# A change to a kernel

A Trainium2 kernel in Tile. Each change is traced through the code before it is run; then its result is given, and at the end why.

## The inputs

From the reference program:

~~~python
D_MODEL = 1024
BATCH = 1
SEQ = 1024
DEPTH = 2
CTX_LEN = 256
GRID_W = 64
EPS = 1e-6
FOURIER_GROUPS = 4
FOURIER_GD = 64
FOURIER_W = FOURIER_GROUPS * FOURIER_GD
ATT_HEADS = 8
ATT_KV_HEADS = 2
ATT_GROUP = ATT_HEADS // ATT_KV_HEADS
HEAD_DIM = 64
ATT_W = ATT_HEADS * HEAD_DIM
ATT_KV_W = ATT_KV_HEADS * HEAD_DIM
HG_HEADS = 4
HG_DK = 64
HG_DV = 64
HG_W = HG_HEADS * HG_DK
MIX_W = FOURIER_W + ATT_W + HG_W
OFF_FOURIER = 0
OFF_Q = OFF_FOURIER + FOURIER_W
OFF_K = OFF_Q + ATT_W
OFF_V = OFF_K + ATT_KV_W
OFF_FF = OFF_V + ATT_KV_W
OFF_FB = OFF_FF + HG_W
OFF_I = OFF_FB + HG_W
OFF_HQ = OFF_I + HG_W
OFF_G = OFF_HQ + HG_W
PROJ_W = OFF_G + HG_W
D_FF = -(-8 * D_MODEL // (3 * 256)) * 256
ROPE_THETA = 10000.0
Q_BLOCK = 128
HG_CHUNK = 64
kernel_name = "hybrid_fourier_gqa_hgrn2_dit_prefix"
_drawn_inputs = setup_inputs
def setup_inputs(seed: int = 0) -> dict:
    key = jax.random.key(seed)
    ks = jax.random.split(key, 18)
    nrm = jax.random.normal
    f32 = jnp.float32
    return {
        "x": nrm(ks[0], (BATCH, SEQ, D_MODEL), f32),
        "c": nrm(ks[1], (BATCH, D_MODEL), f32),
        "ctx": nrm(ks[2], (BATCH, CTX_LEN, D_MODEL), f32),
        "c_ctx": nrm(ks[3], (D_MODEL,), f32),
        "w_ada": nrm(ks[4], (DEPTH, D_MODEL, 6 * D_MODEL), f32) * D_MODEL ** -0.5,
        "b_ada": nrm(ks[5], (DEPTH, 6 * D_MODEL), f32) * 0.02,
        "w_in": nrm(ks[6], (DEPTH, D_MODEL, PROJ_W), f32) * D_MODEL ** -0.5,
        "w_four": nrm(ks[7], (DEPTH, FOURIER_W, FOURIER_W), f32) * FOURIER_W ** -0.5,
        "q_norm": 1.0 + 0.02 * nrm(ks[8], (DEPTH, HEAD_DIM), f32),
        "k_norm": 1.0 + 0.02 * nrm(ks[9], (DEPTH, HEAD_DIM), f32),
        "hg_lb_logits": 0.5 * nrm(ks[10], (2, DEPTH, HG_W), f32),
        "hg_norm": 1.0 + 0.02 * nrm(ks[11], (DEPTH, HG_DV), f32),
        "w_out": nrm(ks[12], (DEPTH, MIX_W, D_MODEL), f32) * MIX_W ** -0.5,
        "w_gate": nrm(ks[13], (DEPTH, D_MODEL, D_FF), f32) * D_MODEL ** -0.5,
        "w_up": nrm(ks[14], (DEPTH, D_MODEL, D_FF), f32) * D_MODEL ** -0.5,
        "w_down": nrm(ks[15], (DEPTH, D_FF, D_MODEL), f32) * D_FF ** -0.5,
        "final_norm": 1.0 + 0.02 * nrm(ks[16], (D_MODEL,), f32),
    }
def setup_inputs(seed=0):
    import zlib
    import numpy as np
    out = dict(_drawn_inputs(seed))
    spreads = {}
    factors = {'ctx': 3.187, 'q_norm': 8.0, 'k_norm': 8.0, 'hg_norm': 8.0, 'final_norm': 2.841}
    for name, (base, spread) in spreads.items():
        noise = np.random.default_rng([zlib.crc32(name.encode()), seed]).standard_normal(out[name].shape)
        drawn = base * np.exp(spread * noise) if base else spread * noise
        out[name] = __import__('jax').numpy.asarray(drawn.astype(out[name].dtype))
    for name, factor in factors.items():
        out[name] = (out[name] * factor).astype(out[name].dtype)
    return out
~~~

## The kernel

This version passes the check below. Parts that the changes do not touch are left out, as marked.

~~~python
import itertools
from contextlib import ExitStack
import numpy as np
import concourse.bass as bass
import concourse.tile as tile
from concourse import mybir
from concourse._compat import with_exitstack
F32 = mybir.dt.float32
F32R = mybir.dt.float32r
U8 = mybir.dt.uint8
AF = mybir.ActivationFunctionType
ALU = mybir.AluOpType
AX = mybir.AxisListType
PSUM = bass.MemoryType.PSUM
P = 128
D = 1024
KD = 8
S = 1024
CTX = 256
T = S + CTX
DEPTH = 2
DFF = 2816
NFF = DFF // P
EPS = 1e-6
OFF_Q, OFF_K, OFF_V, OFF_FF, OFF_FB, OFF_I, OFF_HQ, OFF_G = 256, 768, 896, 1024, 1280, 1536, 1792, 2048
LEVELS = (32, 16, 8, 4, 2, 1)
MASK = {m: i for i, m in enumerate(LEVELS)}
# ... lines 28 to 67 left out
    for mm in LEVELS:
# ... lines 69 to 72 left out
RAWB = 2
WB = 2
WAB = 2
TB = 5
PAB = 6
ACB = 4
QAB = 8
PSB = {"mm": 2, "sc": 2, "mx": 2, "pv": 2}
AHEAD = 2
DELAY = 2
ORDER = (2, 3, 4, 6, 7, 0, 1, 5)
RATE = 1.2
CHUNKS = ((0, 256), (256, 512), (768, 512))
class Kern:
    def __init__(self, ctx, tc, I, C, out, dbg=None, stop=99):
        self.tc, self.nc, self.I, self.C, self.out = tc, tc.nc, I, C, out
        self.dbg = dbg or {}
        self.stop = stop
        E = ctx.enter_context
        self.cst = E(tc.tile_pool(name="cst", bufs=1))
        self.s5 = E(tc.tile_pool(name="s5", bufs=NS5))
        self.wp = E(tc.tile_pool(name="wp", bufs=3))
        self.tp = E(tc.tile_pool(name="tp", bufs=3))
        self.sp = E(tc.tile_pool(name="sp", bufs=4))
        self.pp = E(tc.tile_pool(name="pp", bufs=2, space=PSUM))
        self.dr = E(tc.tile_pool(name="dr", bufs=1, space=bass.MemoryType.DRAM))
        self.n = 0
    def five(self, name, dt=F32, shape=(P, T)):
        return self.s5.tile(list(shape), dt, tag="s5", name=name)
    def t2(self, name, dt=F32, tag="t2", bufs=TB):
        return self.tp.tile([P, 512], dt, tag=tag, name=name, bufs=bufs)
    def ps(self, tag, name, shape=(P, 512), dt=F32):
        return self.pp.tile(list(shape), dt, tag=tag, name=name, bufs=PSB[tag])
    def split(self, src, hi, lo):
        self.nc.scalar.copy(out=hi, in_=src)
        self.nc.vector.tensor_tensor(out=lo, in0=src, in1=hi, op=ALU.subtract)
    def mm3(self, out, terms):
        n = len(terms)
        for i, (lh, ll, rh, rl) in enumerate(terms):
            self.nc.tensor.matmul(out, lh, rh, start=(i == 0), stop=False)
            self.nc.tensor.matmul(out, lh, rl, start=False, stop=False)
            self.nc.tensor.matmul(out, ll, rh, start=False, stop=(i == n - 1))
    def dump(self, name, ap):
        if name in self.dbg:
            self.nc.sync.dma_start(out=self.dbg[name], in_=ap)
    def exp_ln_set(self, after=None):
        nc = self.nc
        load = mybir.InstLoadActFuncSet(name=nc.get_next_instruction_name(), engine=mybir.EngineType.Activation,
                                        act_func_set_id=6, ins=[], outs=[])
        with self.tc.issue_after(after) if after is not None else ExitStack():
            nc.scalar.add_instruction(load)
        return load
    def consts(self):
        nc, C, I = self.nc, self.C, self.I
# ... lines 127 to 130 left out
        self.c["ident"] = self.cst.tile([P, P], F32, name="c_ident")
# ... lines 132 to 134 left out
        nc.tensor.transpose(ptr[:, 0:16], cv, self.c["ident"][0:16, 0:16])
        sc32 = self.cst.tile([P, KD, 32], F32, name="sc32")
# ... lines 137 to 139 left out
        ones = self.cst.tile([P, P], F32, name="ones")
        nc.vector.memset(ones, 1.0)
        self.c["ones"] = ones
        eps = self.cst.tile([P, 1], F32, name="eps")
        nc.vector.memset(eps, EPS)
        self.eps = eps
    def vectors(self):
        nc, C, I = self.nc, self.C, self.I
        rows = self.t2("rows")[:, 0:P]
        nc.vector.memset(rows, 0.0)
        nc.sync.dma_start(out=rows[24:120], in_=I["b_ada"].rearrange("l (m p) -> (l m) p", p=P))
        nc.sync.dma_start(out=rows[16:24], in_=I["hg_lb_logits"].rearrange("a b (j p) -> (a b j) p", p=P))
        for i, nm in enumerate(("q_norm", "k_norm", "hg_norm")):
            for h in range(2):
                nc.sync.dma_start(out=rows[120 + 2 * i:122 + 2 * i, 64 * h:64 * h + 64], in_=I[nm])
        ptr = self.ps("mx", "ptr")
        nc.tensor.transpose(ptr[:, 0:P], rows, self.c["ident"])
        colv = self.cst.tile([P, P], F32, name="colv")
        nc.vector.tensor_copy(out=colv, in_=ptr[:, 0:P])
        self.colv = colv
        self.c["blk"] = self.cst.tile([P, P], F32, name="c_blk")
        nc.sync.dma_start(out=self.c["blk"], in_=C["blk"])
        self.c["masks"] = self.cst.tile([P, 6, 64], U8, name="c_masks")
        mi = self.t2("mi", mybir.dt.int32)[:, 0:384].rearrange("p (a b) -> p a b", b=64)
        nc.sync.dma_start(out=mi, in_=C["masks"])
        nc.vector.tensor_copy(out=self.c["masks"], in_=mi)
    def lower_bounds(self):
        nc = self.nc
        lg = self.colv[:, 16:24].rearrange("p (a b j) -> p a b j", a=2, b=2)
        self.lb = self.cst.tile([P, 2, 2], F32, name="lb")
        self.om = self.cst.tile([P, 2, 2], F32, name="om")
        self.lnom = self.cst.tile([P, 2, 2], F32, name="lnom")
        mxv = self.cst.tile([P, 2, 2], F32, name="lbmx")
        e = self.cst.tile([P, 2, 2, 2], F32, name="lbe")
        z = self.cst.tile([P, 2, 2, 2], F32, name="lbz")
        sm = self.cst.tile([P, 2, 2], F32, name="lbs")
        v = nc.vector
        v.tensor_tensor(out=mxv, in0=lg[:, :, 0], in1=lg[:, :, 1], op=ALU.max)
        for b in range(2):
            v.tensor_tensor(out=z[:, :, b], in0=lg[:, :, b], in1=mxv, op=ALU.subtract)
        nc.scalar.activation(out=e, in_=z, func=AF.Exp)
        v.tensor_tensor(out=sm, in0=e[:, :, 0], in1=e[:, :, 1], op=ALU.add)
        v.reciprocal(out=mxv, in_=sm)
        v.tensor_tensor(out=self.lb, in0=e[:, :, 1], in1=mxv, op=ALU.mult)
        v.tensor_tensor(out=self.om, in0=e[:, :, 0], in1=mxv, op=ALU.mult)
        nc.scalar.activation(out=sm, in_=sm, func=AF.Ln)
        v.tensor_tensor(out=self.lnom, in0=z[:, :, 0], in1=sm, op=ALU.subtract)
    def gain(self, nm, l):
        r = {"q_norm": 120, "k_norm": 122, "hg_norm": 124}[nm] + l
        return self.colv[:, r:r + 1]
    def ada(self, l, thirds=(0, 1, 2), tags=("wa",)):
        nc = self.nc
        if thirds[0] == 0:
            self.mod[l] = self.cst.tile([P, 6, KD, 2], F32, name=f"mod{l}")
        tag = itertools.cycle(tags)
        for a in thirds:
            acc = self.ps("pv", f"ada{l}_{a}")
            for k in range(KD):
                for q in range(4):
                    t = next(tag)
                    w = self.t2(f"wa{l}_{a}_{k}_{q}", tag=t, bufs={"wa": WAB, "pa": PAB, "acc": ACB}[t])
                    c0 = a * 2048 + q * 512
                    nc.sync.dma_start(out=w, in_=self.I["w_ada"][l, k * P:(k + 1) * P, c0:c0 + 512])
                    nc.tensor.matmul(acc[32 * q:32 * q + 32], self.sc32[:, k, :], w, start=(k == 0), stop=(k == KD - 1))
                yield
            rowsb = self.t2(f"adar{l}_{a}")
            nc.scalar.copy(out=rowsb, in_=acc)
            pt = self.ps("mx", f"adat{l}_{a}")
            for b in range(4):
                nc.tensor.transpose(pt[:, b * P:(b + 1) * P], rowsb[:, b * P:(b + 1) * P], self.c["ident"])
            src = pt.rearrange("p (b q r) -> p q b r", b=4, q=4)
            dst = self.mod[l].rearrange("p v (hh b) s -> p (v hh) b s", b=4)[:, 4 * a:4 * a + 4]
            bia = self.colv[:, 24 + 48 * l + 16 * a:24 + 48 * l + 16 * a + 16].rearrange("p (q b) -> p q b", b=4)
            for s in range(2):
                nc.vector.tensor_tensor(out=dst[:, :, :, s], in0=src[:, :, :, s], in1=bia, op=ALU.add)
            for vec in (1, 4):
                lo, hi = 2 * a, 2 * a + 2
                if lo <= vec < hi:
                    nc.vector.tensor_scalar(out=self.mod[l][:, vec], in0=self.mod[l][:, vec], scalar1=1.0, scalar2=None, op0=ALU.add)
            yield
    def rstd(self, ss, n, width, name):
        r = self.t2(name, tag="t2", bufs=TB)
        self.nc.scalar.activation(out=r[:, :n], in_=ss[:, :n], func=AF.Ln, scale=1.0 / width, bias=self.eps)
        self.nc.scalar.activation(out=r[:, :n], in_=r[:, :n], func=AF.Exp, scale=-0.5)
        return r
    def modulate(self, src, r, d, s, l, vsc, vsh, hi, lo):
        nc = self.nc
        n = src.shape[-1]
        sc, sh = self.mod[l][:, vsc, d, s:s + 1], self.mod[l][:, vsh, d, s:s + 1]
        u = self.t2("hf")[:, :n]
        nc.vector.scalar_tensor_tensor(out=u, in0=src, scalar=sc, in1=r, op0=ALU.mult, op1=ALU.mult)
        if d % 2:
            nc.scalar.activation(out=u, in_=u, func=AF.Identity, bias=sh)
            nc.scalar.copy(out=hi, in_=u)
            nc.gpsimd.tensor_tensor(out=lo, in0=u, in1=hi, op=ALU.subtract)
        else:
            nc.scalar.activation(out=hi, in_=u, func=AF.Identity, bias=sh)
            nc.vector.scalar_tensor_tensor(out=lo, in0=u, scalar=sh, in1=hi, op0=ALU.add, op1=ALU.subtract)
    def new_h(self, tag):
        self.hh = [self.five(f"{tag}hh{d}", F32R) for d in range(KD)]
        self.hl = [self.five(f"{tag}hl{d}", F32R) for d in range(KD)]
    def first_chunk(self, ci):
        nc, I = self.nc, self.I
        c0, n = CHUNKS[ci]
        xs = []
        for t in range(n // P):
            tok = c0 + t * P
            src = I["ctx"][0, tok:tok + P] if ci == 0 else I["x"][0, tok - CTX:tok - CTX + P]
            if ci < 2:
                xt = self.wp.tile([P, D], F32, tag=("raw", "wh", "wl")[tok // P % 3], name=f"xt{tok}", bufs=2)
                nc.sync.dma_start(out=xt, in_=src)
                xs.append([xt[:, 0:512], xt[:, 512:D]])
            else:
                xs.append([self.t2(f"xt{tok}{b}", tag="qa", bufs=QAB) for b in range(2)])
                for b in range(2):
                    nc.sync.dma_start(out=xs[-1][b], in_=src[:, b * 512:(b + 1) * 512])
        yield
        R = self.ps(("sc", "sc", "mx")[ci], f"fr{ci}")
        for t, xt in enumerate(xs):
            ss = self.sp.tile([P, 2], F32, name="fss")
            for b in range(2):
                nc.scalar.activation(out=self.t2("junk"), in_=xt[b], func=AF.Square, accum_out=ss[:, b:b + 1])
            r = self.sp.tile([P, 1], F32, name="fr")
            nc.vector.tensor_tensor(out=r, in0=ss[:, 0:1], in1=ss[:, 1:2], op=ALU.add)
            nc.scalar.activation(out=r, in_=r, func=AF.Ln, scale=1.0 / D, bias=self.eps)
            nc.scalar.activation(out=r, in_=r, func=AF.Exp, scale=-0.5)
            rb = self.t2("rb")[:, 0:P]
            nc.vector.tensor_scalar(out=rb, in0=self.c["ones"], scalar1=r, scalar2=None, op0=ALU.mult)
            nc.tensor.matmul(R[:, t * P:(t + 1) * P], rb, self.c["ident"])
        for d in range(KD):
            pt = self.ps("mm", f"xtp{ci}_{d}")
            for t, xt in enumerate(xs):
                nc.tensor.transpose(pt[:, t * P:(t + 1) * P], xt[d // 4][:, d % 4 * P:d % 4 * P + P], self.c["ident"])
            if d % 2:
                nc.scalar.copy(out=self.xT[d][:, c0:c0 + n], in_=pt[:, :n])
            else:
                nc.vector.tensor_copy(out=self.xT[d][:, c0:c0 + n], in_=pt[:, :n])
        nc.vector.tensor_copy(out=self.R[:, c0:c0 + n], in_=R[:, :n])
        yield
    def squares(self, acc, d, ci):
        nc = self.nc
        c0, n = CHUNKS[ci]
        x = self.xT[d][:, c0:c0 + n]
        if d == 0:
            nc.scalar.activation(out=acc[:, :n], in_=x, func=AF.Square)
            return
        sq = self.t2("sq")[:, :n]
        nc.scalar.activation(out=sq, in_=x, func=AF.Square)
        (nc.vector if d % 2 else nc.gpsimd).tensor_tensor(out=acc[:, :n], in0=acc[:, :n], in1=sq, op=ALU.add)
    def square_acc(self, ci):
        return self.t2(f"sqa{ci}", tag="acc", bufs=ACB)
    def square_sum(self, acc, ci):
        n = CHUNKS[ci][1]
        ss = self.ps("pv", f"ss{ci}")
        self.nc.tensor.matmul(ss[:, :n], self.c["ones"], acc[:, :n])
        return ss
    def norm_chunk(self, tag, l, vsc, vsh, ci, ss):
        self.modulate_chunk(l, vsc, vsh, ci, self.rstd(ss, CHUNKS[ci][1], D, f"{tag}r{ci}"))
    def modulate_chunk(self, l, vsc, vsh, ci, r):
        c0, n = CHUNKS[ci]
        for d in range(KD):
            cs = slice(c0, c0 + n)
            self.modulate(self.xT[d][:, cs], r[:, :n], d, 1 if ci == 0 else 0, l, vsc, vsh, self.hh[d][:, cs], self.hl[d][:, cs])
    def slab(self, src, name, width=P):
        nc = self.nc
        raw = self.wp.tile([P, KD, width], F32, tag="raw", name="r" + name, bufs=RAWB)
        nc.sync.dma_start(out=raw, in_=src)
        hi = self.wp.tile([P, KD, width], F32R, tag="wh", name="h" + name, bufs=WB)
        lo = self.wp.tile([P, KD, width], F32R, tag="wl", name="l" + name, bufs=WB)
        self.split(raw, hi, lo)
        return hi, lo
    def proj_slab(self, l, c0):
        return self.slab(self.I["w_in"][l, :, c0:c0 + P].rearrange("(k p) c -> p k c", p=P), f"win{l}_{c0}")
    def proj_chunk(self, l, c0, slab, ci, consume):
        hi, lo = slab
        t0, n = CHUNKS[ci]
        acc = self.ps("mm", f"u{l}_{c0}_{ci}")
        self.mm3(acc[:, :n], [(hi[:, k], lo[:, k], self.hh[k][:, t0:t0 + n], self.hl[k][:, t0:t0 + n]) for k in range(KD)])
        consume(ci, t0, n, acc[:, :n])
    def proj(self, l, c0, chunks, consume):
        slab = self.proj_slab(l, c0)
        for ci in chunks:
            self.proj_chunk(l, c0, slab, ci, consume)
    def qk_norm_rope(self, l, nm, ci, t0, n, acc, dst):
        nc = self.nc
        g = self.gain(nm, l)
        q = self.t2("qraw")
        nc.scalar.copy(out=q[:, :n], in_=acc)
        sq = self.t2("qsq")
        nc.scalar.activation(out=sq[:, :n], in_=acc, func=AF.Square)
        ss = self.ps("mx", "qss")
        nc.tensor.matmul(ss[:, :n], self.c["blk"], sq[:, :n])
        r = self.rstd(ss, n, 64, "qr")
        if ci == 0:
            nc.vector.scalar_tensor_tensor(out=dst, in0=q[:, :n], scalar=g, in1=r[:, :n], op0=ALU.mult, op1=ALU.mult)
            return
        x0 = t0 - CTX
        rot = self.ps("mx", "qrot")
        nc.tensor.matmul(rot[:, :n], self.permg[nm], q[:, :n])
        nc.vector.tensor_tensor(out=sq[:, :n], in0=rot[:, :n], in1=self.sin[:, x0:x0 + n], op=ALU.mult)
        nc.vector.scalar_tensor_tensor(out=q[:, :n], in0=q[:, :n], scalar=g, in1=self.cos[:, x0:x0 + n], op0=ALU.mult, op1=ALU.mult)
        nc.vector.tensor_tensor(out=q[:, :n], in0=q[:, :n], in1=sq[:, :n], op=ALU.add)
        nc.vector.tensor_tensor(out=dst, in0=q[:, :n], in1=r[:, :n], op=ALU.mult)
    def attention_setup(self, l):
        nc = self.nc
        self.cos = self.five(f"cos{l}", shape=(P, S))
        self.sin = self.five(f"sin{l}", shape=(P, S))
        nc.sync.dma_start(out=self.cos, in_=self.C["cos"])
        nc.sync.dma_start(out=self.sin, in_=self.C["sin"])
        self.permg = {}
        for nm in ("q_norm", "k_norm"):
            self.permg[nm] = self.sp.tile([P, P], F32, tag="pg" + nm, name=f"pg{nm}{l}", bufs=1)
            nc.sync.dma_start(out=self.permg[nm], in_=self.C["perm"])
            nc.vector.tensor_scalar(out=self.permg[nm], in0=self.permg[nm], scalar1=self.gain(nm, l), scalar2=None, op0=ALU.mult)
    def keys(self, l):
        nc = self.nc
# ... lines 356 to 359 left out
        def consume(ci, t0, n, acc):
            k = self.t2("kro")[:, :n]
            self.qk_norm_rope(l, "k_norm", ci, t0, n, acc, k)
            for g in range(2):
                own = slice(64 * g, 64 * g + 64)
                oth = slice(64 - 64 * g, P - 64 * g)
                nc.scalar.copy(out=self.K1[g][own, t0:t0 + n], in_=k[own])
                nc.vector.tensor_tensor(out=self.K1[g][oth, t0:t0 + n], in0=k[own], in1=self.K1[g][own, t0:t0 + n], op=ALU.subtract)
                nc.scalar.copy(out=self.K2[g][0:64, t0:t0 + n], in_=k[own])
        self.proj(l, OFF_K, (0, 1, 2), consume)
    def value_weights(self, l):
        nc = self.nc
        W = 384
        src = self.I["w_in"][l].rearrange("(k p) c -> p k c", p=P)
        wh = [self.t2(f"wvh{l}_{k}", F32R, tag="qa", bufs=QAB)[:, 0:W] for k in range(KD)]
        wl = [self.t2(f"wvl{l}_{k}", F32R, tag=("pa", "acc")[k // 6], bufs=(PAB, ACB)[k // 6])[:, 0:W] for k in range(KD)]
        for k in range(KD):
            raw = self.wp.tile([P, W], F32, tag="raw", name=f"rv{l}_{k}", bufs=RAWB)
            nc.sync.dma_start(out=raw[:, 0:P], in_=src[:, k, OFF_V:OFF_V + P])
            nc.sync.dma_start(out=raw[:, P:W], in_=src[:, k, OFF_I:OFF_I + 256])
            self.split(raw, wh[k], wl[k])
        self.wv = wh, wl
    def values(self, l):
        nc = self.nc
        W = 384
        wh, wl = self.wv
        if True:
            self.V = self.five(f"V{l}", shape=(P, 10, P))
        for t in range(10):
            acc = self.ps("mm", f"v{l}_{t}")
            ts = slice(t * P, (t + 1) * P)
            self.mm3(acc[:, :W], [(self.hh[k][:, ts], self.hl[k][:, ts], wh[k], wl[k]) for k in range(KD)])
            nc.scalar.copy(out=self.V[:, t], in_=acc[:, 0:P])
            vi = self.t2("vi")
            nc.vector.tensor_copy(out=vi[:, 0:256], in_=acc[:, P:W])
            nc.sync.dma_start(out=self.dv[t], in_=vi[:, 0:256])
    def queries(self, l, j):
        nc = self.nc
        def consume(ci, t0, n, acc):
            q = self.t2("qro")[:, :n]
            self.qk_norm_rope(l, "q_norm", ci, t0, n, acc, q)
            nc.sync.dma_start(out=self.dq[j][:, t0:t0 + n], in_=q)
        self.proj(l, OFF_Q + j * P, (0, 1, 2) if l == 0 else (1, 2), consume)
    def unit_prepare(self, l, i, j, ci, ops):
        nc = self.nc
        t0, n = CHUNKS[ci]
        g = j // 2
        q = self.t2("qf")[:, :n]
        nc.sync.dma_start(out=q, in_=self.dq[j][:, t0:t0 + n])
        if i == 0 or i % 2:
            Q1, Q2 = [[self.t2(f"Q{x}{a}", F32R, tag="qa", bufs=QAB)[:, :n] for a in range(2)] for x in range(2)]
        else:
            Q1, Q2 = [[t[:, a, :n] for a in range(2)] for t in
                      [self.wp.tile([P, 2, 512], F32R, tag=tag, name="Q" + tag, bufs=WB) for tag in ("wh", "wl")]]
# ... lines 414 to 422 left out
        mp = self.sp.tile([P, 8, 3], F32, tag="mp", name="mp", bufs=3)
# ... lines 424 to 431 left out
        if len(ranges) > 1:
            m = self.sp.tile([P, 8], F32, tag="m", name="m", bufs=3)
            nc.vector.tensor_reduce(out=m, in_=mp, axis=AX.X, op=ALU.max)
        pt = self.ps("mx", "mt")
        nc.tensor.transpose(pt[:2 * nt, 0:P], m, self.c["ident"])
        mh = self.sp.tile([8, 2, P], F32R, tag="mh", name="mh", bufs=2)
# ... lines 438 to 448 left out
        acc = [self.t2(f"acc{a}", tag="acc", bufs=ACB)[:, :n] for a in range(2)]
        add = [nc.gpsimd.tensor_tensor, nc.gpsimd.tensor_tensor]
        ps = []
# ... lines 452 to 456 left out
                    sc = self.ps("sc", "sc")
# ... lines 458 to 478 left out
    def unit_finish(self, j, ci, pv, acc):
        nc = self.nc
        n = CHUNKS[ci][1]
        sm = self.ps("mx", "sm")
        for a in range(2):
            nc.tensor.matmul(sm[64 * a:64 * a + 64, :n], self.c["ones"][:, 0:64], acc[a])
        r = self.t2("ar")[:, :n]
        nc.scalar.activation(out=r, in_=sm[:, :n], func=AF.Ln)
        nc.scalar.activation(out=r, in_=r, func=AF.Exp, scale=-1.0)
        nc.vector.tensor_tensor(out=r, in0=pv[:, :n], in1=r, op=ALU.mult)
        nc.sync.dma_start(out=self.dmix[2 + j, :, CHUNKS[ci][0]:CHUNKS[ci][0] + n], in_=r)
    def simple_out(self, idx):
        def consume(ci, t0, n, acc):
            u = self.t2("uo")
            self.nc.scalar.copy(out=u[:, :n], in_=acc)
            self.nc.sync.dma_start(out=self.du[idx][:, t0:t0 + n], in_=u[:, :n])
        return consume
    def log_sigmoid(self, acc, n):
        nc = self.nc
        a = self.t2("lsa")[:, :n]
        nc.scalar.activation(out=a, in_=acc, func=AF.Abs)
        nc.scalar.activation(out=a, in_=a, func=AF.Exp, scale=-1.0)
        nc.scalar.activation(out=a, in_=a, func=AF.Ln, bias=self.c["ones"][:, 0:1])
        nc.vector.scalar_tensor_tensor(out=a, in0=acc, scalar=0.0, in1=a, op0=ALU.min, op1=ALU.subtract)
        return a
    def gate_out(self, l, dr, j):
        nc = self.nc
        v = nc.vector
        def consume(ci, t0, n, acc):
            lf = self.log_sigmoid(acc, n)
            k = self.t2("gk")[:, :n]
            if l == 0:
                v.tensor_tensor(out=k, in0=lf, in1=acc, op=ALU.subtract)
            else:
                v.scalar_tensor_tensor(out=k, in0=lf, scalar=self.lnom[:, dr, j:j + 1], in1=acc, op0=ALU.add, op1=ALU.subtract)
            nc.scalar.activation(out=lf, in_=lf, func=AF.Exp)
            nc.scalar.activation(out=k, in_=k, func=AF.Exp)
            if l:
                v.tensor_scalar(out=lf, in0=lf, scalar1=self.om[:, dr, j:j + 1], scalar2=self.lb[:, dr, j:j + 1], op0=ALU.mult, op1=ALU.add)
            for nm, t in (("f", lf), ("k", k)):
                nc.sync.dma_start(out=self.dg[nm, dr, j][:, t0:t0 + n], in_=t)
        return consume
    def silu_out(self, j):
        nc = self.nc
        def consume(ci, t0, n, acc):
            lf = self.log_sigmoid(acc, n)
            nc.scalar.activation(out=lf, in_=lf, func=AF.Exp)
            nc.vector.tensor_tensor(out=lf, in0=acc, in1=lf, op=ALU.mult)
            nc.sync.dma_start(out=self.dsg[j][:, t0:t0 + n], in_=lf)
        return consume
    def hgrn(self, l, j):
# ... lines 530 to 533 left out
        hs = [slice(0, 64), slice(64, P)]
        def load(src, name, a=0):
            t = self.five(f"{name}{l}_{j}")
            nc.sync.dma_start(out=t[:, a:], in_=src[:, a:])
            return t
        V = [load(self.dg["k", dr, j], f"hk{dr}") for dr in range(2)]
# ... lines 540 to 543 left out
        W = {ci: self.five(f"W{l}_{j}{ci}", shape=(P, 2, CHUNKS[ci][1])) for ci in cis}
        at = {ci: self.five(f"at{l}_{j}{ci}", shape=(P, nbk[ci], P)) for ci in cis}
        for ci in cis:
            nc.gpsimd.memset(Vm[ci], 0.0)
        yield
        for ci in cis:
# ... lines 550 to 553 left out
            lp = self.ps("mm", "lp").rearrange("p (b t) -> p b t", t=64)
# ... lines 555 to 560 left out
        GG = [self.five(f"G{dr}{l}_{j}") for dr in range(2)]
        G = [x for x in f]
# ... lines 563 to 565 left out
        while m < P:
# ... lines 567 to 584 left out
                lp = self.ps("mm", "lp").rearrange("p (b t) -> p b t", t=64)
# ... lines 586 to 616 left out
            G = G2
# ... lines 618 to 623 left out
        for ci in cis:
# ... lines 625 to 628 left out
        ST = [self.five(f"ST{l}_{j}_{dr}", shape=(P, 10, P)) for dr in range(2)]
        for dr in range(2):
# ... lines 631 to 635 left out
                pt = self.ps("mm", "kdt").rearrange("p (c e) -> p c e", e=P)
                for x, c in enumerate(cc):
                    nc.tensor.transpose(pt[:, x], V[dr][:, c * P:(c + 1) * P], self.c["ident"])
                nc.scalar.copy(out=kt[:, i:i + len(cc)], in_=pt[:, :len(cc)])
                kv = self.ps("mm", "kv").rearrange("p (c e) -> p c e", e=P)
# ... lines 641 to 647 left out
        for ci in (0, 1, 2) if l == 0 else (1, 2):
            a, n = CHUNKS[ci]
            o = self.ps("mm", "ho")
# ... lines 651 to 661 left out
            ss = self.ps("mm", "oss")
# ... lines 663 to 668 left out
    def fourier(self, l):
# ... lines 670 to 673 left out
        AB = [[ABs[p][:, i] for p in range(2)] for i in range(2)]
# ... lines 675 to 679 left out
            pa = self.ps("mm", "pab")
# ... lines 681 to 685 left out
        U = []
# ... lines 687 to 693 left out
        for f in range(2):
            hi, lo = [], []
            for kt in range(2):
                raw = self.wp.tile([P, 4, 256], F32, tag="raw", name=f"dft{l}{f}{kt}", bufs=RAWB)
                nc.sync.dma_start(out=raw, in_=self.C["dft"][f, :, kt])
                hi.append(self.five(f"dfth{l}{f}{kt}", F32R, (P, 4, 256)))
                lo.append(self.five(f"dftl{l}{f}{kt}", F32R, (P, 4, 256)))
                self.split(raw, hi[kt], lo[kt])
            dft += [hi, lo]
        yield
        def pq(tok):
            acc = self.ps("mm", "pq")
            ts = slice(tok, tok + P)
            self.mm3(acc, [(U[i][0][:, ts], U[i][1][:, ts], AB[i][0], AB[i][1]) for i in range(2)])
            return acc
        def transform(Y, k2, scale, put):
            for ch in range(2):
                acc = self.ps("mm", "fo")
                terms = []
                for f in range(2):
                    cs = slice(f * 256 + ch * P, f * 256 + ch * P + P)
                    for kt in range(2):
                        terms.append((Y[kt][0][:, cs], Y[kt][1][:, cs], dft[2 * f][kt][:, k2], dft[2 * f + 1][kt][:, k2]))
                self.mm3(acc[:, 0:256], terms)
                put(ch, acc[:, 0:256], scale)
        if l == 0:
# ... lines 720 to 722 left out
            Y = [(Yh[:, kt], Yl[:, kt]) for kt in range(2)]
            def put(ch, acc, scale):
                o = self.t2("fco")
                nc.scalar.activation(out=o[:, 0:256], in_=acc, func=AF.Copy, scale=scale)
                nc.sync.dma_start(out=self.dmix[ch, :, 0:CTX], in_=o[:, 0:256])
            transform(Y, 0, 1.0 / 128, put)
            yield
        R = [[], [], [], []]
        for kt in range(2):
            za, zb, dd = two("za"), two("zb"), two("zd")
            for b in range(4):
                nc.scalar.copy(out=(za if b < 2 else zb)[:, b % 2], in_=pq(CTX + b * 256 + kt * P))
            v.tensor_tensor(out=dd, in0=za, in1=zb, op=ALU.subtract)
            v.tensor_tensor(out=za, in0=za, in1=zb, op=ALU.add)
# ... lines 737 to 740 left out
            A, B = slice(0, 256), slice(256, 512)
# ... lines 742 to 745 left out
            for par, y in ((0, even), (1, odd)):
                h, lo = two(f"yh{par}", F32R), two(f"yl{par}", F32R)
                self.split(y, h, lo)
                for i in range(2):
                    R[par + 2 * i].append((h[:, i], lo[:, i]))
            yield
        O = [self.five(f"fo{l}{ch}", shape=(P, 256, 4)) for ch in range(2)]
        def put(k2):
            def f(ch, acc, scale):
                nc.scalar.activation(out=O[ch][:, :, k2], in_=acc, func=AF.Copy, scale=scale)
            return f
        for k2 in range(4):
            transform(R[k2], k2, 1.0 / 256, put(k2))
            yield
        for ch in range(2):
            nc.sync.dma_start(out=self.dmix[ch, :, CTX:], in_=O[ch].rearrange("p a b -> p (a b)"))
    def out_proj(self, l):
        nc = self.nc
        chunks = (0, 1, 2) if l == 0 else (1, 2)
        t0 = 0 if l == 0 else CTX
        mh = [self.five(f"mh{l}_{k}", F32R) for k in range(KD)]
        ml = [self.five(f"ml{l}_{k}", F32R) for k in range(KD)]
        ss = {ci: self.square_acc(ci) for ci in chunks}
        self.xT = []
        def load():
            d = len(self.xT)
            self.xT.append(self.five(f"xT{l}_{d}"))
            nc.sync.dma_start(out=self.xT[d][:, t0:], in_=self.dx[l][d][:, t0:])
        for ci in chunks:
            for k in ORDER:
                c0, n = CHUNKS[ci]
                m = self.t2("mixf")
                nc.sync.dma_start(out=m[:, :n], in_=self.dmix[k, :, c0:c0 + n])
                self.split(m[:, :n], mh[k][:, c0:c0 + n], ml[k][:, c0:c0 + n])
            if ci < 2:
                load()
        for d in range(KD):
            if d >= len(self.xT):
                load()
            hi, lo = self.slab(self.I["w_out"][l, :, d * P:(d + 1) * P].rearrange("(k p) c -> p k c", p=P), f"wo{l}_{d}")
            for ci in chunks:
                c0, n = CHUNKS[ci]
                acc = self.ps("mm", "oacc")
                self.mm3(acc[:, :n], [(hi[:, k], lo[:, k], mh[k][:, c0:c0 + n], ml[k][:, c0:c0 + n]) for k in ORDER])
                self.add_residual(l, 2, d, ci, acc)
                self.squares(ss[ci], d, ci)
        return ss
    def add_residual(self, l, vec, d, ci, acc):
        c0, n = CHUNKS[ci]
        s = 1 if ci == 0 else 0
        x = self.xT[d][:, c0:c0 + n]
        self.nc.vector.scalar_tensor_tensor(out=x, in0=acc[:, :n], scalar=self.mod[l][:, vec, d, s:s + 1], in1=x, op0=ALU.mult, op1=ALU.add)
    def ffn(self, l, bg, after):
        nc = self.nc
        I = self.I
        chunks = (0, 1, 2) if l == 0 else (1, 2)
        for g in range(NFF // 2):
            A = {}
            for i in range(2):
                f0 = (2 * g + i) * P
                gh, gl = self.slab(I["w_gate"][l, :, f0:f0 + P].rearrange("(k p) c -> p k c", p=P), f"wg{l}_{f0}")
                uh, ul = self.slab(I["w_up"][l, :, f0:f0 + P].rearrange("(k p) c -> p k c", p=P), f"wu{l}_{f0}")
                for ci in chunks:
                    c0, n = CHUNKS[ci]
                    cs = slice(c0, c0 + n)
                    pg, pu = self.ps("mm", "pg"), self.ps("sc", "pu")
                    self.mm3(pg[:, :n], [(gh[:, k], gl[:, k], self.hh[k][:, cs], self.hl[k][:, cs]) for k in range(KD)])
                    self.mm3(pu[:, :n], [(uh[:, k], ul[:, k], self.hh[k][:, cs], self.hl[k][:, cs]) for k in range(KD)])
                    sg = self.t2("sg")
                    self.last_silu = nc.scalar.activation(out=sg[:, :n], in_=pg[:, :n], func=AF.Silu).ins
                    nc.vector.tensor_tensor(out=sg[:, :n], in0=pu[:, :n], in1=sg[:, :n], op=ALU.mult)
                    tag, bufs = (("qa", QAB), ("pa", PAB))[i]
                    A[i, ci] = [self.t2(f"a{p}", F32R, tag=tag, bufs=bufs)[:, :n] for p in "hl"]
                    self.split(sg[:, :n], *A[i, ci])
                    next(bg, None)
            dn = []
            for i in range(2):
                f0 = (2 * g + i) * P
                dn.append(self.slab(I["w_down"][l, f0:f0 + P, :].rearrange("p (k c) -> p k c", c=P), f"wd{l}_{f0}"))
            last = g == NFF // 2 - 1
            if last:
                self.load = load = self.exp_ln_set(self.last_silu)
            def down(ci, d):
                acc = self.ps("mx", "fd")
                n = CHUNKS[ci][1]
                self.mm3(acc[:, :n], [(dn[i][0][:, d], dn[i][1][:, d], *A[i, ci]) for i in range(2)])
                self.add_residual(l, 5, d, ci, acc)
            if not last:
                for d in range(KD):
                    for ci in chunks:
                        down(ci, d)
                continue
            for ci in chunks:
                ss = self.square_acc(ci) if l + 1 < DEPTH else None
                for d in range(KD):
                    down(ci, d)
                    if ss is not None:
                        self.squares(ss, d, ci)
                with self.tc.issue_after(load):
                    after(ci, ss)
    def final(self, ci):
        nc = self.nc
        if ci == 1:
            self.gf = [self.t2(f"gf{b}", tag="acc", bufs=ACB) for b in range(2)]
            for b in range(2):
                nc.sync.dma_start(out=self.gf[b], in_=self.I["final_norm"][b * 512:(b + 1) * 512].rearrange("(o d) -> o d", o=1).to_broadcast([P, 512]))
        gf = self.gf
        for t in range(4 * ci - 4, 4 * ci):
            xt = self.wp.tile([P, D], F32, tag="raw", name=f"xo{t}", bufs=RAWB)
            ss = self.sp.tile([P, 2], F32, name="oss2")
            for b in range(2):
                pt = self.ps("mm", "xop")
                for d in range(4):
                    nc.tensor.transpose(pt[:, d * P:(d + 1) * P], self.xT[4 * b + d][:, CTX + t * P:CTX + (t + 1) * P], self.c["ident"])
                nc.scalar.activation(out=xt[:, b * 512:(b + 1) * 512], in_=pt, func=AF.Square, accum_out=ss[:, b:b + 1])
                nc.vector.tensor_copy(out=xt[:, b * 512:(b + 1) * 512], in_=pt)
            r = self.sp.tile([P, 1], F32, name="orr")
            nc.vector.tensor_tensor(out=r, in0=ss[:, 0:1], in1=ss[:, 1:2], op=ALU.add)
            nc.scalar.activation(out=r, in_=r, func=AF.Ln, scale=1.0 / D, bias=self.eps)
            nc.scalar.activation(out=r, in_=r, func=AF.Exp, scale=-0.5)
            for b in range(2):
                xb = xt[:, b * 512:(b + 1) * 512]
                nc.vector.scalar_tensor_tensor(out=xb, in0=xb, scalar=r, in1=gf[b], op0=ALU.mult, op1=ALU.mult)
            nc.sync.dma_start(out=self.out[0, t * P:(t + 1) * P, :], in_=xt)
    def run(self):
        nc = self.nc
        self.mod = {}
        self.dq = [self.dr.tile([P, T], F32, name=f"dq{i}") for i in range(4)]
        self.dv = self.dr.tile([10, P, 256], F32, name="dv")
        self.du = [self.dr.tile([P, T], F32, name=f"du{i}") for i in range(4)]
        self.dsg = [self.dr.tile([P, T], F32, name=f"dsg{i}") for i in range(2)]
        self.dg = {(nm, dr, j): self.dr.tile([P, T], F32, name=f"d{nm}{dr}{j}") for nm in "fk" for dr in range(2) for j in range(2)}
        self.dmix = self.dr.tile([KD, P, T], F32, name="dmix")
        self.dx = [[self.dr.tile([P, T], F32, name=f"dx{l}_{i}") for i in range(KD)] for l in range(DEPTH)]
        self.consts()
        self.load = self.exp_ln_set(self.last_silu)
        with self.tc.issue_after(self.load):
            self.new_h("a0")
            self.xT = [self.five(f"x0T{d}") for d in range(KD)]
            self.R = self.five("R")
            first = [self.first_chunk(ci) for ci in range(3)]
            for f in first:
                next(f)
            self.vectors()
            for f in first:
                next(f)
            early = [self.proj_slab(0, c0) for c0 in (0, P)]
            for _ in self.ada(0, (0,), ("pa",) * PAB + ("acc",) * ACB + ("wa",) * WAB):
                pass
            for ci in range(3):
                c0, n = CHUNKS[ci]
                self.modulate_chunk(0, 1, 0, ci, self.R[:, c0:c0 + n])
                for i in range(2):
                    self.proj_chunk(0, i * P, early[i], ci, self.simple_out(i))
            for d in range(KD):
                nc.sync.dma_start(out=self.dx[0][d], in_=self.xT[d])
            self.lower_bounds()
        for l in range(DEPTH):
            with self.tc.issue_after(self.load):
                self.mixers(l)
            if self.stop <= 1 + 2 * l:
                return
            bg = self.ada(1) if l == 0 else iter(())
            def after(ci, ss):
                if l + 1 == DEPTH:
                    self.final(ci)
                    return
                c0, n = CHUNKS[ci]
                if ci == 0:
                    for _ in bg:
                        pass
                    self.new_h("a1")
                self.norm_chunk("a1", 1, 1, 0, ci, self.square_sum(ss, ci))
                if ci:
                    for d in range(KD):
                        nc.sync.dma_start(out=self.dx[1][d][:, c0:c0 + n], in_=self.xT[d][:, c0:c0 + n])
            self.ffn(l, bg, after)
            if "x2_%d" % l in self.dbg:
                for d in range(KD):
                    nc.sync.dma_start(out=self.dbg["x2_%d" % l][d][:, CTX * l:], in_=self.xT[d][:, CTX * l:])
            if self.stop <= 2 + 2 * l:
                return
    def mixers(self, l):
        nc = self.nc
        full = (0, 1, 2)
        part = (0, 1, 2) if l == 0 else (1, 2)
        bg = self.ada(0, (1, 2)) if l == 0 else iter(())
        step = lambda k=1: [next(bg, None) for _ in range(k)]
        if l:
            for i in range(2):
                self.proj(l, i * P, part, self.simple_out(i))
        self.proj(l, OFF_HQ, part, self.simple_out(2))
        self.proj(l, OFF_G, part, self.silu_out(0))
        self.value_weights(l)
        self.values(l)
# ... lines 941 to 950 left out
        def prepare(i):
            if i < len(units):
                ops[i] = []
                return self.unit_prepare(l, i, *units[i], ops[i])
            return iter(())
        for i in range(AHEAD):
            for _ in prepare(i):
                pass
        for j in range(2):
            for dr in range(2):
                self.proj(l, (OFF_FF, OFF_FB)[dr] + j * P, full, self.gate_out(l, dr, j))
                step(2)
            if j:
                self.proj(l, OFF_HQ + j * P, part, self.simple_out(2 + j))
                self.proj(l, OFF_G + j * P, part, self.silu_out(j))
        step(99)
        other = itertools.chain(self.hgrn(l, 0), self.hgrn(l, 1), self.fourier(l))
        credit = 0.0
        self.pending = None
        for i, u in enumerate(units):
            ahead = prepare(i + AHEAD)
            for _ in self.unit_attend(l, *u, *ops.pop(i)):
                next(ahead, None)
                credit += RATE
                while credit >= 1:
                    next(other, None)
                    credit -= 1
            for _ in ahead:
                pass
        self.pending()
        for _ in other:
            pass
        ss = self.out_proj(l)
        for d in range(KD):
            if ("x1_%d" % l) in self.dbg:
                nc.sync.dma_start(out=self.dbg["x1_%d" % l][d][:, CTX * l:], in_=self.xT[d][:, CTX * l:])
        if "mix%d" % l in self.dbg:
            nc.sync.dma_start(out=self.dbg["mix%d" % l], in_=self.dmix)
        if self.stop <= 1 + 2 * l:
            return
        self.new_h(f"f{l}")
        for ci in part:
            self.norm_chunk(f"f{l}", l, 4, 3, ci, self.square_sum(ss[ci], ci))
@with_exitstack
def build(ctx: ExitStack, tc: tile.TileContext, I, C, out, dbg=None, stop=99):
    Kern(ctx, tc, I, C, out, dbg, stop).run()
_INS = ["x", "c", "ctx", "c_ctx", "w_ada", "b_ada", "w_in", "w_four", "q_norm", "k_norm",
        "hg_lb_logits", "hg_norm", "w_out", "w_gate", "w_up", "w_down", "final_norm"]
def kernel(**inputs):
    import concourse.bacc as bacc
    from concourse.bass_utils import run_bass_kernel_spmd
    nc = bacc.Bacc("TRN2", target_bir_lowering=False, num_devices=1)
    arrays, I, C = {}, {}, {}
    for name in _INS:
        a = np.ascontiguousarray(inputs[name])
        arrays[f"in_{name}_dram"] = a
        I[name] = nc.dram_tensor(f"in_{name}_dram", a.shape, mybir.dt.from_np(a.dtype), kind="ExternalInput").ap()
    for name, a in _constants().items():
        arrays[f"const_{name}_dram"] = a
        C[name] = nc.dram_tensor(f"const_{name}_dram", a.shape, mybir.dt.from_np(a.dtype), kind="ExternalInput").ap()
    out = nc.dram_tensor("out_0_dram", (1, S, D), F32, kind="ExternalOutput").ap()
    with tile.TileContext(nc) as tc:
        build(tc, I, C, out)
    r = run_bass_kernel_spmd(nc, [arrays], core_ids=[0])
    return r.results[0]["out_0_dram"]
~~~

## The check

Each version is built for the chip and then run in the instruction-level simulator with its race detector on. The run must end, and the outputs must be finite and agree with the reference within bounds. A version can fail by a data race, a semaphore race, a deadlock, NaN or inf, wrong values, a read of memory that it has not written, or a refusal by the build. The simulator fills memory that was never written with NaN and refuses most reads of bytes that still belong to an earlier tile. Tile gives a tile its slot at its first write; tiles of one tag take their slots in the order in which the code first writes them, while other ready work may be reordered; a deadlock over slots is found when the kernel is built.

## Change 1, to the kernel above

~~~diff
--- before.py
+++ after.py
@@ -316,6 +316,15 @@
         acc = self.ps("mm", f"u{l}_{c0}_{ci}")
         self.mm3(acc[:, :n], [(hi[:, k], lo[:, k], self.hh[k][:, t0:t0 + n], self.hl[k][:, t0:t0 + n]) for k in range(KD)])
         consume(ci, t0, n, acc[:, :n])
+    def early_slabs(self, l):
+        if l == 0:
+            self.early = [(i * P, self.simple_out(i)) for i in range(2)]
+        else:
+            self.early = [((OFF_FF, OFF_FB)[dr], self.gate_out(l, dr, 0)) for dr in range(2)]
+        self.early = [(c0, self.proj_slab(l, c0), out) for c0, out in self.early]
+    def early_chunk(self, l, ci):
+        for c0, slab, out in self.early:
+            self.proj_chunk(l, c0, slab, ci, out)
     def proj(self, l, c0, chunks, consume):
         slab = self.proj_slab(l, c0)
         for ci in chunks:
@@ -779,19 +788,32 @@
                 self.split(m[:, :n], mh[k][:, c0:c0 + n], ml[k][:, c0:c0 + n])
             if ci < 2:
                 load()
-        for d in range(KD):
+        slabs = {}
+        def slab(d):
             if d >= len(self.xT):
                 load()
-            hi, lo = self.slab(self.I["w_out"][l, :, d * P:(d + 1) * P].rearrange("(k p) c -> p k c", p=P), f"wo{l}_{d}")
+            slabs[d] = self.slab(self.I["w_out"][l, :, d * P:(d + 1) * P].rearrange("(k p) c -> p k c", p=P), f"wo{l}_{d}")
+        def block(d, ci):
+            c0, n = CHUNKS[ci]
+            hi, lo = slabs[d]
+            acc = self.ps("mm", "oacc")
+            self.mm3(acc[:, :n], [(hi[:, k], lo[:, k], mh[k][:, c0:c0 + n], ml[k][:, c0:c0 + n]) for k in ORDER])
+            self.add_residual(l, 2, d, ci, acc)
+            self.squares(ss[ci], d, ci)
+        for d in range(KD - 2):
+            slab(d)
             for ci in chunks:
-                c0, n = CHUNKS[ci]
-                acc = self.ps("mm", "oacc")
-                self.mm3(acc[:, :n], [(hi[:, k], lo[:, k], mh[k][:, c0:c0 + n], ml[k][:, c0:c0 + n]) for k in ORDER])
-                self.add_residual(l, 2, d, ci, acc)
-                self.squares(ss[ci], d, ci)
-        return ss
-    def add_residual(self, l, vec, d, ci, acc):
-        c0, n = CHUNKS[ci]
+                block(d, ci)
+        slab(KD - 2)
+        slab(KD - 1)
+        self.hh, self.hl = mh, ml
+        for ci in chunks:
+            block(KD - 2, ci)
+            block(KD - 1, ci)
+            self.norm_chunk(f"f{l}", l, 4, 3, ci, self.square_sum(ss[ci], ci))
+    def add_residual(self, l, vec, d, ci, acc, o=0, n=None):
+        c0 = CHUNKS[ci][0] + o
+        n = n or CHUNKS[ci][1]
         s = 1 if ci == 0 else 0
         x = self.xT[d][:, c0:c0 + n]
         self.nc.vector.scalar_tensor_tensor(out=x, in0=acc[:, :n], scalar=self.mod[l][:, vec, d, s:s + 1], in1=x, op0=ALU.mult, op1=ALU.add)
@@ -825,48 +847,58 @@
             last = g == NFF // 2 - 1
             if last:
                 self.load = load = self.exp_ln_set(self.last_silu)
-            def down(ci, d):
+            def down(ci, d, o=0, n=None):
+                n = n or CHUNKS[ci][1]
                 acc = self.ps("mx", "fd")
-                n = CHUNKS[ci][1]
-                self.mm3(acc[:, :n], [(dn[i][0][:, d], dn[i][1][:, d], *A[i, ci]) for i in range(2)])
-                self.add_residual(l, 5, d, ci, acc)
+                self.mm3(acc[:, :n], [(dn[i][0][:, d], dn[i][1][:, d], *[x[:, o:o + n] for x in A[i, ci]]) for i in range(2)])
+                self.add_residual(l, 5, d, ci, acc, o, n)
             if not last:
                 for d in range(KD):
                     for ci in chunks:
                         down(ci, d)
-                continue
-            for ci in chunks:
-                ss = self.square_acc(ci) if l + 1 < DEPTH else None
-                for d in range(KD):
-                    down(ci, d)
-                    if ss is not None:
-                        self.squares(ss, d, ci)
+            elif l + 1 < DEPTH:
+                ss = {}
+                for ci in chunks:
+                    ss[ci] = self.square_acc(ci)
+                    for d in range(KD):
+                        down(ci, d)
+                        self.squares(ss[ci], d, ci)
+                    if ci == 1:
+                        with self.tc.issue_after(load):
+                            after(0, ss[0])
                 with self.tc.issue_after(load):
-                    after(ci, ss)
-    def final(self, ci):
-        nc = self.nc
-        if ci == 1:
+                    self.early_slabs(l + 1)
+                    self.early_chunk(l + 1, 0)
+                    for ci in (1, 2):
+                        after(ci, ss[ci])
+                        self.early_chunk(l + 1, ci)
+            else:
+                for ci, o, n in ((1, 0, 512), (2, 0, 256), (2, 256, 256)):
+                    for d in range(KD):
+                        down(ci, d, o, n)
+                    with self.tc.issue_after(load):
+                        self.final(CHUNKS[ci][0] + o, n)
+    def final(self, c0, n):
+        nc = self.nc
+        if c0 == CTX:
             self.gf = [self.t2(f"gf{b}", tag="acc", bufs=ACB) for b in range(2)]
             for b in range(2):
                 nc.sync.dma_start(out=self.gf[b], in_=self.I["final_norm"][b * 512:(b + 1) * 512].rearrange("(o d) -> o d", o=1).to_broadcast([P, 512]))
-        gf = self.gf
-        for t in range(4 * ci - 4, 4 * ci):
-            xt = self.wp.tile([P, D], F32, tag="raw", name=f"xo{t}", bufs=RAWB)
+        for t in range(c0 // P, (c0 + n) // P):
             ss = self.sp.tile([P, 2], F32, name="oss2")
-            for b in range(2):
-                pt = self.ps("mm", "xop")
+            pts = [self.ps(tag, "xop") for tag in ("mm", "sc")]
+            for b, pt in enumerate(pts):
                 for d in range(4):
-                    nc.tensor.transpose(pt[:, d * P:(d + 1) * P], self.xT[4 * b + d][:, CTX + t * P:CTX + (t + 1) * P], self.c["ident"])
-                nc.scalar.activation(out=xt[:, b * 512:(b + 1) * 512], in_=pt, func=AF.Square, accum_out=ss[:, b:b + 1])
-                nc.vector.tensor_copy(out=xt[:, b * 512:(b + 1) * 512], in_=pt)
+                    nc.tensor.transpose(pt[:, d * P:(d + 1) * P], self.xT[4 * b + d][:, t * P:(t + 1) * P], self.c["ident"])
+                nc.scalar.activation(out=self.t2("junk"), in_=pt, func=AF.Square, accum_out=ss[:, b:b + 1])
             r = self.sp.tile([P, 1], F32, name="orr")
             nc.vector.tensor_tensor(out=r, in0=ss[:, 0:1], in1=ss[:, 1:2], op=ALU.add)
             nc.scalar.activation(out=r, in_=r, func=AF.Ln, scale=1.0 / D, bias=self.eps)
             nc.scalar.activation(out=r, in_=r, func=AF.Exp, scale=-0.5)
-            for b in range(2):
-                xb = xt[:, b * 512:(b + 1) * 512]
-                nc.vector.scalar_tensor_tensor(out=xb, in0=xb, scalar=r, in1=gf[b], op0=ALU.mult, op1=ALU.mult)
-            nc.sync.dma_start(out=self.out[0, t * P:(t + 1) * P, :], in_=xt)
+            for b, pt in enumerate(pts):
+                xb = self.t2("xo")
+                nc.vector.scalar_tensor_tensor(out=xb, in0=pt, scalar=r, in1=self.gf[b], op0=ALU.mult, op1=ALU.mult)
+                nc.sync.dma_start(out=self.out[0, t * P - CTX:(t + 1) * P - CTX, b * 512:(b + 1) * 512], in_=xb)
     def run(self):
         nc = self.nc
         self.mod = {}
@@ -889,42 +921,30 @@
             self.vectors()
             for f in first:
                 next(f)
-            early = [self.proj_slab(0, c0) for c0 in (0, P)]
+            self.early_slabs(0)
             for _ in self.ada(0, (0,), ("pa",) * PAB + ("acc",) * ACB + ("wa",) * WAB):
                 pass
             for ci in range(3):
                 c0, n = CHUNKS[ci]
                 self.modulate_chunk(0, 1, 0, ci, self.R[:, c0:c0 + n])
-                for i in range(2):
-                    self.proj_chunk(0, i * P, early[i], ci, self.simple_out(i))
+                self.early_chunk(0, ci)
             for d in range(KD):
                 nc.sync.dma_start(out=self.dx[0][d], in_=self.xT[d])
             self.lower_bounds()
         for l in range(DEPTH):
             with self.tc.issue_after(self.load):
                 self.mixers(l)
-            if self.stop <= 1 + 2 * l:
-                return
             bg = self.ada(1) if l == 0 else iter(())
             def after(ci, ss):
-                if l + 1 == DEPTH:
-                    self.final(ci)
-                    return
                 c0, n = CHUNKS[ci]
                 if ci == 0:
                     for _ in bg:
                         pass
-                    self.new_h("a1")
                 self.norm_chunk("a1", 1, 1, 0, ci, self.square_sum(ss, ci))
                 if ci:
                     for d in range(KD):
                         nc.sync.dma_start(out=self.dx[1][d][:, c0:c0 + n], in_=self.xT[d][:, c0:c0 + n])
             self.ffn(l, bg, after)
-            if "x2_%d" % l in self.dbg:
-                for d in range(KD):
-                    nc.sync.dma_start(out=self.dbg["x2_%d" % l][d][:, CTX * l:], in_=self.xT[d][:, CTX * l:])
-            if self.stop <= 2 + 2 * l:
-                return
     def mixers(self, l):
         nc = self.nc
         full = (0, 1, 2)
@@ -958,7 +978,8 @@
                 pass
         for j in range(2):
             for dr in range(2):
-                self.proj(l, (OFF_FF, OFF_FB)[dr] + j * P, full, self.gate_out(l, dr, j))
+                if l == 0 or j:
+                    self.proj(l, (OFF_FF, OFF_FB)[dr] + j * P, full, self.gate_out(l, dr, j))
                 step(2)
             if j:
                 self.proj(l, OFF_HQ + j * P, part, self.simple_out(2 + j))
@@ -980,17 +1001,7 @@
         self.pending()
         for _ in other:
             pass
-        ss = self.out_proj(l)
-        for d in range(KD):
-            if ("x1_%d" % l) in self.dbg:
-                nc.sync.dma_start(out=self.dbg["x1_%d" % l][d][:, CTX * l:], in_=self.xT[d][:, CTX * l:])
-        if "mix%d" % l in self.dbg:
-            nc.sync.dma_start(out=self.dbg["mix%d" % l], in_=self.dmix)
-        if self.stop <= 1 + 2 * l:
-            return
-        self.new_h(f"f{l}")
-        for ci in part:
-            self.norm_chunk(f"f{l}", l, 4, 3, ci, self.square_sum(ss[ci], ci))
+        self.out_proj(l)
 @with_exitstack
 def build(ctx: ExitStack, tc: tile.TileContext, I, C, out, dbg=None, stop=99):
     Kern(ctx, tc, I, C, out, dbg, stop).run()
~~~

### Trace

1. Hunks in order.
- `early_slabs`/`early_chunk`: two projection slabs (tags raw, wh, wl, 2 slots each), PSUM tag mm, writes to `du` or `dg`.
- `out_proj`: last two slabs held together; chunks outermost for d=6,7; `self.hh, self.hl = mh, ml`; norm done in place. Tags acc, pv, mm, t2.
- `add_residual`: offset `o` and width `n`.
- `ffn` last group: `down` with offsets; layer 0 keeps three `ss`; layer 1 uses pieces 512, 256, 256.
- `final(c0, n)`: rows read directly from PSUM tags mm and sc; junk and xo in t2.
- `run`: uses `early_slabs(0)`; `new_h("a1")` and the stop/debug exits go.
- `mixers`: skips gates j=0 of layer 1; norm loop and `new_h(f"f{l}")` go.

2. `out_proj`, layer 0. The chunk loop loads xT[0] at ci=0 and xT[1] at ci=1. `slab(0)` and `slab(1)` load nothing; `slab(2)` finds len 2 and loads. At `slab(6)` len is 6, at `slab(7)` it is 7, so both load. Layer 1 has chunks (1,2), loads only xT[0] early, and `slab(1)` continues. Every `block` finds its xT.

3. Do two held slabs exhaust wh/wl? Slabs 6 and 7 take the two slots of slabs 4 and 5, whose last readers, `block(4, ci)` and `block(5, ci)`, are already issued in code. No third slab is first-written before blocks 6 and 7 finish. Two tiles for two slots: this holds.

4. The in-place norm: does `norm_chunk` overwrite mh columns still needed? For ci=0 it writes 0:256. The readers of those columns are `block(d,0)` for d=0..5, then `block(6,0)` and `block(7,0)`, all earlier in code. Chunk 1 still needs 256:768 and chunk 2 needs 768:1280, both disjoint. `mm3` is fully emitted before the norm, so Tile records the write-after-read. `proj_chunk` is not called between the reassignment and the FFN, so nobody reads half-replaced data as hh.

5. Is `ss[ci]` complete before its sum? `squares` runs d=0 first (a plain write), d=1..5 in the main loop, then 6, 7 for this chunk, then `square_sum`. All eight residuals of chunk ci are also in xT by then. The modulation vectors 2, 3 and 4 come from `ada(0,(1,2))`, drained by `step(99)`; for layer 1 all of `ada(1)` is drained at the latest in `after(0)`.

6. Columns 0:256 of mh in layer 1 are never written. The FFN there uses chunks (1,2), and `final` starts at 256. Nothing reads them, so no unwritten bytes arise.

7. s5 pressure. Formerly mh, ml and xT (24 tiles) were live, then 16 fresh f tiles, later 16 a1 tiles. Now the 16 mh/ml tiles serve all three roles. They live until the layer 1 projections end, just as the a1 tiles did. NS5 is in a left-out line, but the printed demand falls.

8. Layer 0, last FFN group. The `pg` and `pu` matmuls of all chunks precede `down`, so hh may be overwritten by `after`. Order: down(0), down(1), after(0), down(2), early slabs, early_chunk 0, after(1), early_chunk 1, after(2), early_chunk 2. The acc tag holds ss[0], ss[1], ss[2]: three of ACB=4, and ss[0] is released by its `square_sum`. A uses qa (6 of 8) and pa (6 of 6), no acc.

9. Could the early slabs wait on the `dn` slabs in a cycle? `dn` fills both wh and wl slots; its last readers are down(2, 0..7), emitted before `early_slabs(1)`. Those readers need PSUM mx, xT and A only, none of which wait on the early slabs. `after(1)` and `after(2)`, between the early chunks, use t2 and pv, not wp. No cycle.

10. t2 with TB=5: `rstd`'s r lives over eight `hf` tiles; `gate_out` holds lf and k until their DMAs. These are sequential in code, so at most r plus one u is needed, then two. For these tiles a later first write waits only on earlier code. This also finishes.

11. Activation ordering. `exp_ln_set(self.last_silu)` precedes; `after`, early slabs and chunks sit in `issue_after(load)`. The added ACT work is Copy, Abs, Exp, Ln and Identity. Edges run from load to later-traced instructions, and load depends on a Silu traced before it, so no loop of edges. Set 6's contents are not printed, but `log_sigmoid` ran under the same load before. The ScalarE page of the Trainium skill names a set with both exp and ln.

12. Are gates of layer 1, j=0, all produced? `early_chunk(1, ci)` runs for 0, 1, 2 with both dr, writing `dg["f"/"k", dr, 0]` over 0:1280. That replaces `full` in the skipped `proj`. `lb`, `om` and `lnom` come from `lower_bounds` in layer 0. The overwritten DRAM tiles were read by layer 0's hgrn loads, earlier in code; Tile orders the write. For l=0, j=0 the condition `l == 0 or j` keeps the original projection, and layer 1 still projects `i * P` for Fourier.

13. `final` arithmetic. Calls: c0=256, n=512 gives t=2..5; c0=768 gives 6,7; c0=1024 gives 8,9. Output rows `t * P - CTX` run 0 to 1023, each column half once. `gf` is made at c0==CTX, the first call. In `down`, o=256 slices A columns 256:512, and `add_residual` uses 768+256=1024 up to 1280. acc[:, :256] matches.

14. Operands in `final`: `in0=pt` is the only PSUM tensor; `r` is a [P,1] scalar in SBUF, `gf` in SBUF, output SBUF. The PSUM page of the Trainium skill permits one PSUM tensor input to VectorE. The Square on ScalarE and the VectorE read share a bank, but r depends on the accumulated ss, so the second follows the first; Tile also serializes a bank. Four transposes fill all 512 columns before reading.

15. Slots in `final`: mm and sc take one each per t, two slots each; junk, junk, xo, xo rotate in five t2 slots. Each xo is freed by its output DMA. gf stays in two acc slots with no later claimant. The downs of the next piece use mx only, and write other xT columns than those already transposed. It drains.

16. Weighing: no certain fault emerged. The riskiest access is the in-place write of hh over mh, closed by `block(KD - 1, ci)` standing before `self.norm_chunk(...)` and by disjoint chunk columns. Next is the early gate path, closed by `after(ci, ss[ci])` before `self.early_chunk(l + 1, ci)`. Left-out parts of mixers and unit_attend stay unjudged. The forecast is that the version finishes with correct values.

Verdict before the run: it passes the check (chance of passing: 88 in 100).

### Result

The version passed the check.

## Why change 1 passed

A near version deadlocked:

~~~text
DeadlockException: Deadlock detected!
Tile rv0_0_1086 (needed by I-1087, InstDMACopy from kernel.py::387) is waiting for a slot of tag 'raw' of pool 'wp' (bufs=2); all of that tag's slots are held by rwin0_1792_875, rwin0_2048_965.
Tile hwin0_1792_877 (needed by I-879, InstTensorCopy from kernel.py::107) is waiting for a slot of tag 'wh' of pool 'wp' (bufs=2); all of that tag's slots are held by hwin0_0_456, hwin0_128_462.
Tile pgq_norm1_15348 (needed by I-15349, InstDMACopy from kernel.py::361) is waiting for a slot of tag 'pgq_norm' of pool 'sp' (bufs=1); all of that tag's slots are held by pgq_norm0_1446.
[cut]
~~~

From that version to this one:

~~~diff
--- before.py
+++ after.py
@@ -864,11 +864,13 @@
                         down(ci, d)
                         self.squares(ss[ci], d, ci)
-                    if ci == 2:
-                        self.early_slabs(l + 1)
-                    if ci:
+                    if ci == 1:
                         with self.tc.issue_after(load):
-                            after(ci - 1, ss[ci - 1])
+                            after(0, ss[0])
                 with self.tc.issue_after(load):
-                    after(2, ss[2])
+                    self.early_slabs(l + 1)
+                    self.early_chunk(l + 1, 0)
+                    for ci in (1, 2):
+                        after(ci, ss[ci])
+                        self.early_chunk(l + 1, ci)
             else:
                 for ci, o, n in ((1, 0, 512), (2, 0, 256), (2, 256, 256)):
@@ -940,5 +942,4 @@
                         pass
                 self.norm_chunk("a1", 1, 1, 0, ci, self.square_sum(ss, ci))
-                self.early_chunk(1, ci)
                 if ci:
                     for d in range(KD):
~~~

The easiest place to break is `self.early`, a single attribute that `early_slabs(0)` fills in `run` and `early_slabs(l + 1)` refills in the last FFN group of layer 0. Here `self.early_slabs(l + 1)` stands directly before `self.early_chunk(l + 1, 0)`, so each read meets layer 1's slabs, and layer 0's pair is last read by `early_chunk(0, ci)`.

In the near version `after` itself called `self.early_chunk(1, ci)`, and `after(0, ss[0])` came at ci=1, before `early_slabs(l + 1)` at ci=2. That call still read layer 0's list, which would also be wrong work. It kept `hwin0_0_456` and `hwin0_128_462` alive until the end of layer 0. The message names these two as holders of both `wh` slots, while `hwin0_1792_877`, a later tile in the code, waits. The late reader lies behind that waiting tile, so neither can proceed. The `raw` line follows from it: the splits that would read `rwin0_1792_875` cannot start. The `pgq_norm` wait is likely downstream too.

The rule is in the stated slot order and the message: a slot stays held until its tile's last reader, and tiles of one tag are first written in code order. The deadlock was found in the build, so no program existed. The chip behaviour of the passing version was not run.

The trace in hindsight. The forecast was right. Step 8 decided it by listing the order "early slabs, early_chunk 0, after(1)", with step 9 testing the slots of the new slabs. 

The trace never asks which list `self.early` holds at each `early_chunk`. It ranks the in-place write of hh over mh as riskiest, so the near version's fault is closed by the listed order and not by name. The result settles the doubts over slots in steps 3, 9, 10 and 15 for the build. Step 7 rested on `NS5` from a left-out line, and step 11 on unprinted contents of set 6.

To carry over. When a change keeps prefetched tiles in an attribute that is refilled for a later layer, check at every call that reads it which fill came last. A read before the refill extends the old tiles' lifetime, and with two slots per tag that blocks the tiles written in between.
